# A change to a kernel

A Trainium2 kernel in raw Bass. Each change is traced through the code before it is run; then its result is given, and at the end why.

## The inputs

From the reference program:

~~~python
D_MODEL = 2048
BATCH = 1
SEQ = 256
DEPTH = 2
DEC_BATCH = 8
DEC_SEQ = 8
PAST_LEN = 2048
PAGE_SIZE = 128
N_A = DEPTH // 2
N_B = DEPTH - N_A
CONV_CH = D_MODEL
CONV_W = 3
N_HEADS = 16
N_KV = 4
GRP = N_HEADS // N_KV
HEAD_DIM = D_MODEL // N_HEADS
N_BRANCH = 3
BLK = 64
N_SEL = 16
WINDOW = 512
Q_BLK = 64
ROPE_THETA = 10000.0
EPS = 1e-6
NEG = -1e30
FORCE = 1e3
kernel_name = 'yoco_shortconv_nsa_step'
_drawn_inputs = setup_inputs
def setup_inputs(seed: int = 0) -> dict:
    key = jax.random.key(seed)
    ks = jax.random.split(key, 18)
    n_pages = PAST_LEN // PAGE_SIZE
    n_used = DEC_BATCH * n_pages
    n_pool = n_used + max(1, n_used // 4)
    win_buf = min(WINDOW, PAST_LEN)
    HD = N_HEADS * HEAD_DIM
    def nrm(k, shape, scale=1.0):
        return jax.random.normal(k, shape, jnp.float32) * scale
    return {
        'x_prompt': nrm(ks[0], (BATCH, SEQ, D_MODEL)),
        'x_sample': nrm(ks[1], (DEC_BATCH, DEC_SEQ, D_MODEL)),
        'state_conv': nrm(ks[2], (N_A, DEC_BATCH, CONV_W - 1, CONV_CH)),
        'cache_kv': nrm(ks[3], (n_pool, PAGE_SIZE, 4, N_KV, HEAD_DIM)),
        'state_win': nrm(ks[4], (DEC_BATCH, win_buf, 2, N_KV, HEAD_DIM)),
        'page_table': jax.random.permutation(ks[5], n_pool)[:n_used].reshape(DEC_BATCH, n_pages).astype(jnp.int32),
        'g_a': 1.0 + nrm(ks[6], (N_A, D_MODEL), 0.02),
        'w_in_a': nrm(ks[7], (N_A, D_MODEL, 4 * CONV_CH), D_MODEL ** -0.5),
        'conv_w': nrm(ks[8], (N_A, CONV_W, CONV_CH), CONV_W ** -0.5),
        'w_out_a': nrm(ks[9], (N_A, CONV_CH, D_MODEL), CONV_CH ** -0.5),
        'g_kv': 1.0 + nrm(ks[10], (D_MODEL,), 0.02),
        'w_kv': nrm(ks[11], (D_MODEL, N_BRANCH * 2 * N_KV * HEAD_DIM), D_MODEL ** -0.5),
        'g_k': 1.0 + nrm(ks[12], (N_BRANCH, HEAD_DIM), 0.02),
        'w_cmp': (1.0 + nrm(ks[13], (BLK, 2, N_KV), 0.1)) / BLK,
        'g_b': 1.0 + nrm(ks[14], (N_B, D_MODEL), 0.02),
        'w_qz': nrm(ks[15], (N_B, D_MODEL, 4 * HD + N_BRANCH * N_HEADS), D_MODEL ** -0.5),
        'g_q': 1.0 + nrm(ks[16], (N_B, HEAD_DIM), 0.02),
        'w_out_b': nrm(ks[17], (N_B, HD, D_MODEL), HD ** -0.5),
    }
def setup_inputs(seed=0):
    import zlib
    import numpy as np
    out = dict(_drawn_inputs(seed))
    spreads = {}
    factors = {'cache_kv': 3.613, 'g_kv': 2.858, 'g_k': 4.137, 'w_cmp': 8.0, 'g_b': 8.0, 'g_q': 8.0}
    for name, (base, spread) in spreads.items():
        noise = np.random.default_rng([zlib.crc32(name.encode()), seed]).standard_normal(out[name].shape)
        drawn = base * np.exp(spread * noise) if base else spread * noise
        out[name] = __import__('jax').numpy.asarray(drawn.astype(out[name].dtype))
    for name, factor in factors.items():
        out[name] = (out[name] * factor).astype(out[name].dtype)
    return out
~~~

## The kernel

This version passes the check below. Parts that the changes do not touch are left out, as marked.

~~~python
from contextlib import ExitStack
import numpy as np
import concourse.bass as bass
import concourse.mybir as mybir
F32 = mybir.dt.float32
FR = mybir.dt.float32r
BF16 = mybir.dt.bfloat16
I32 = mybir.dt.int32
ACT = mybir.ActivationFunctionType
ALU = mybir.AluOpType
AX = mybir.AxisListType
P = 128
D = 2048
KT = D // P
NP = 256
B, T = 8, 8
NS = B * T
NT = NP + NS
H, G = 16, 4
HD = 128
PAST, PAGE, BLK, WIN = 2048, 128, 64, 512
N_SEL = 16
NPG = PAST // PAGE
NBK = PAST // BLK
PBK = NP // BLK
MID = NBK - 2
KEEP = N_SEL - 3
EPS = 1e-6
NEG = -1e30
SCALE = HD ** -0.5
UNIT = 256
GATES = 3 * H
WS = 4
WSZ = KT // 4 * UNIT
GK = 2
GSZ = GK * UNIT
GPS = WSZ // GSZ
HS = 4
HALF = KT // 2 // GK
ZS = 2
CS = 2
CPG = 4
GROUPS = NPG // CPG
VS = 5
VSZ = 2 * G * HD
TOK = ((0, P), (P, P), (NP, NS))
class Chain:
    def __init__(self, eng, sem):
        self.eng, self.sem, self.base, self.n = eng, sem, 0, 0
    def __call__(self, ins):
        self.n += 1
        ins.then_inc(self.sem, 1)
        self.eng.wait_ge(self.sem, self.base + self.n)
    def enter(self, i, per):
        self.start, self.per = self.base + self.n, per
        self.base, self.n = i * per + self.start, 0
    def leave(self, trips):
        assert self.n == self.per, (self.n, self.per)
        self.base, self.n = self.start + trips * self.per, 0
T_USES = ([("keys", c, g) for c in range(2) for g in range(G)] + [("probs_win", 0, 0)]
          + [("keys", c, g) for c in range(2, 5) for g in range(G)]
          + [("probs_sel", c, 0) for c in range(4)] + [("probs_new", 0, 0)]
          + [("prompt", c, 0) for c in range(3)] + [("prompt_cmp", 0, 0)])
NTU = len(T_USES)
assert NTU % 2 == 0
CHUNKS = 1 + PAST // 512
NSU = CHUNKS + 4
NMU = 11
KEY_USE = (0, 2, 4, 8, 10)
VWIN_USE, VSEL_USE, V_USES = 6, 12, 20
def build(nc, ins, consts, outs, scratch):
    (x_prompt, x_sample, state_conv, cache_kv, state_win, page_table, g_a, w_in_a, conv_w, w_out_a,
     g_kv, w_kv, g_k, w_cmp, g_b, w_qz, g_q, w_out_b) = ins
    y_p, y_s, conv_p, conv_s, rows_p, rows_s, win_p, win_s = outs
    gates_dram, x1_dram = scratch
    with ExitStack() as ctx:
        def sem(name):
            return ctx.enter_context(nc.semaphore(name))
        ps = ctx.enter_context(nc.psum_tensor("ps", [P, 8, 512], F32))
        def sb(name, *shape, dt=F32):
            return ctx.enter_context(nc.sbuf_tensor(name, [P, *shape], dt))
        ident, ones, group, causal = (sb(n, P) for n in ("ident", "ones", "group", "causal"))
        cosT, sinT = sb("cosT", NT), sb("sinT", NT)
        newmask = sb("newmask", B, NS)
        winmask = sb("winmask", T)
        tri = sb("tri", MID, MID, dt=BF16)
        pcmask, pckeep = sb("pcmask", 2, PBK), sb("pckeep", 2, PBK)
        vecT = sb("vecT", 100)
        w8 = sb("w8", 2, G, 2 * NBK - 2)
        w2 = w8[:, :, :, NBK - 2:NBK]
        own = sb("own", P)
        ptab = sb("ptab", B * NPG, dt=I32)
        pcvT = sb("pcvT", G, PBK)
        kcT, vcN = sb("kcT", B, P), sb("vcN", B, HD)
        WRING = 7168
# ... lines 96 to 99 left out
        BIG = 30480
        big = sb("big", BIG)
        class Region:
            def __init__(self, lo, hi):
                self.at, self.hi = lo, hi
            def take(self, *shape):
                n = int(np.prod(shape))
                v = big[:, self.at:self.at + n]
                self.at += n
                assert self.at <= self.hi, ("region", self.at, self.hi)
                if len(shape) > 1:
                    names = "abcd"[:len(shape)]
                    v = v.rearrange(f"p ({' '.join(names)}) -> p {' '.join(names)}", **dict(zip(names, shape)))
                return v
# ... lines 114 to 117 left out
        VLO = WSZ + 2048
        assert ZS * GSZ <= WSZ and VLO + (VS - 1) * VSZ <= WRING and VLO + VSZ >= WS * WSZ
        vslot = [wring[:, VLO + s * VSZ:VLO + (s + 1) * VSZ].rearrange("p (k c) -> p k c", k=2) for s in range(VS - 1)]
        XLO = BIG - KT * NT
# ... lines 122 to 133 left out
        HEADS = tmp.at
# ... lines 135 to 141 left out
        yT = early.take(KT, NT)
        pgs = early.take(CS, CPG, 2 * G * HD)
        pg = [pgs[:, s] for s in range(CS)]
        xin = big[:, KT * NT:KT * NT + 3 * D].rearrange("p (t d) -> p t d", t=3)
        cpad = early.take(2, NP + 2)
        spad = early.take(2, B, T + 2)
        csb = early.take(2, NT)
        ssum = big[:, early.at:early.at + 4 * NT].rearrange("p (q t) -> p q t", q=4)
        ez, bc = (early.take(2, NT) for _ in range(2))
# ... lines 151 to 155 left out
        vecs, stin = small[:, 0:P], small[:, P:P + D]
        trif = small[:, P + D:P + D + MID * MID].rearrange("p (j i) -> p j i", i=MID)
        crow = pgs[:, 0].rearrange("p t c -> p (t c)")[:, 0:D]
        hnf = [early.take(GK, NT) for _ in range(4)]
# ... lines 160 to 162 left out
        LATE = main.at
        KTb = main.take(G, 512)
        Pp = KTb.rearrange("p g k -> p (g k)")[:, 0:4 * 384].rearrange("p (a q) -> p a q", a=4)
        S = main.take(WIN + NS + PAST + NS)
        PT = [main.take(4, P) for _ in range(2)]
# ... lines 168 to 178 left out
        msb = main.take(P)
        pcm, psc, bmask = main.take(P), main.take(NBK), main.take(NBK)
        pcT = main.take(H * T)
        pcTp = main.take(2, NP)
# ... lines 183 to 191 left out
        WN, SL, SN = WIN, WIN + NS, WIN + NS + PAST
        CS_BANKS = (5, 6, 7, 3)
        KT_BANKS, VT_BANKS = (2, 3, 1), (6, 7, 0)
        x_in, misc_in, consts_in = [sem("x_in0"), sem("x_in1")], sem("misc_in"), sem("consts_in")
        w2_zero, w2_done, consts_used = sem("w2_zero"), sem("w2_done"), sem("consts_used")
        tp_full, tpd_free, tpa_free = sem("tp_full"), sem("tpd_free"), sem("tpa_free")
# ... lines 198 to 206 left out
        c_out, h_used, e_out, zc_used, b_used, y_out = (sem(n) for n in (
            "c_out", "h_used", "e_out", "zc_used", "b_used", "y_out"))
# ... lines 209 to 212 left out
        dchain, achain = sem("dchain"), sem("achain")
# ... lines 214 to 230 left out
        U_MIX, U_KV, U_QUERY, U_OUT = 64, 80, 104, 120
        G_Z = U_OUT * HALF
        ZG = 3 * KT // GK
        G_OUT = G_Z + B * ZG
        HDALL = H * HD
        def wload(sp, w, half, col, use, n):
            col = sp.snap(col)
            for q in range(2):
                s, row = (2 * n + q) % WS, (2 * half + q) * D // 4
                sp.wait_ge(split_out, use * HALF + GPS * (q + 1))
                sp.sem_inc(wait_carrier, 1)
                sp.dma_start(slot[s], w[row:row + D // 4, bass.ds(col, UNIT)]
                             .rearrange("(k p) c -> p k c", p=P)).then_inc(w_full[s], 16)
        def empty_t(eng, copy, n, i):
            kind, c, g = T_USES[n]
            bank = 4 + n % 2
            if kind == "keys":
                eng.wait_ge(*((s_full, i * NSU + c) if c else (m_full, i * NMU + 1)))
            eng.wait_ge(t_full, i * NTU + n + 1)
            four = ps[:, bank, :].rearrange("p (a q) -> p a q", a=4)
            if kind == "keys":
                ins = copy(KTb[:, g, :], ps[:, bank, :])
            elif kind in ("probs_win", "probs_sel"):
                ins = copy(PT[c % 2], four)
            elif kind == "probs_new":
                ins = copy(PTn[0:NS, 0, :], ps[0:NS, bank, 0:P])
            elif kind == "prompt":
                ins = copy(Pp[:, :, c * P:(c + 1) * P], four)
            else:
                ins = copy(pcTp[0:PBK], ps[0:PBK, bank, :].rearrange("p (t q) -> p t q", t=2))
            ins.then_inc(t_free, 1)
        NORM_A, MIXED, NORM_KV, NORM_B, GATED = range(1, 6)
        RAWS = (NORM_A, NORM_KV, NORM_B)
        PIECES = KT // GK
        piece = lambda q: slice(GK * q, GK * q + GK)
        def normed(buf):
            return lambda q: [((slice(None), piece(q)), buf[q % len(buf)])]
        def mixed(q):
            return [((slice(None), piece(q)), yT[:, piece(q)])]
        def gated(q):
            return [((slice(None), piece(q), slice(0, NP)), qP[:, piece(q)]),
                    ((slice(None), piece(q), slice(NP, NT)), oTs[:, piece(q)])]
        SMAX, SSUM = 52, 56
        N_CONSTS = 13
        block = ctx.enter_context(nc.Block())
        @block.sync
        def _(sp):
            sp.dma_start(ident[:], consts["ident"]).then_inc(x_in[0], 16)
            for half in range(2):
                cols = slice(half * D // 2, (half + 1) * D // 2)
                for tt, (t0, n) in enumerate(TOK[:2]):
                    sp.dma_start(xin[:, tt, cols], x_prompt[0, t0:t0 + n, cols]).then_inc(x_in[half], 16)
                sp.dma_start(xin[0:NS, 2, cols], x_sample.rearrange("b t d -> (b t) d")[:, cols]).then_inc(x_in[half], 16)
            sp.dma_start(ones[:], consts["ones"]).then_inc(x_in[1], 16)
            sp.dma_start(vecs[0:16, :], g_a.rearrange("l (k p) -> (l k) p", p=P)).then_inc(misc_in, 16)
            sp.dma_start(vecs[16:32, :], g_kv.rearrange("(k p) -> k p", p=P)).then_inc(misc_in, 16)
            sp.dma_start(vecs[32:48, :], g_b.rearrange("l (k p) -> (l k) p", p=P)).then_inc(misc_in, 16)
            sp.dma_start(vecs[48:96, :], conv_w.rearrange("l w (k p) -> (l w k) p", p=P)).then_inc(misc_in, 16)
            sp.dma_start(vecs[96:99, :], g_k).then_inc(misc_in, 16)
            sp.dma_start(vecs[99:100, :], g_q).then_inc(misc_in, 16)
            sp.dma_start(stin[0:2 * B, :], state_conv.rearrange("l b w d -> (l b w) d")).then_inc(misc_in, 16)
            for half in range(2):
                wload(sp, w_in_a[0], half, D, half, half)
            for t, name in ((group, "group"), (causal, "causal"), (cosT, "cosT"), (sinT, "sinT"),
                            (newmask, "newmask"), (winmask, "winmask"), (trif, "tri"), (pcmask, "pcmask"), (pckeep, "pckeep"),
                            (own, "own")):
                sp.dma_start(t[:] if t is not trif else t, consts[name]).then_inc(consts_in, 16)
            sp.dma_start(ptab[0:1, :], page_table.rearrange("(o b) n -> o (b n)", o=1)).then_inc(consts_in, 16)
            for lo in (0, BLK):
                sp.dma_start(csb[lo:lo + BLK, 0, 0:2 * G], w_cmp.rearrange("l c g -> l (c g)")).then_inc(consts_in, 16)
            sp.wait_ge(consts_in, 16 * N_CONSTS)
            def conv_step(i, first):
                for n in range(8):
                    quarter, half = (1, 2, 3, 0)[n // 2], n % 2
                    if not (first and n < 2):
                        wload(sp, w_in_a[0], half, i * UNIT + quarter * D, i * 8 + n, n)
                    if first and n == 0:
                        sp.wait_ge(tp_full, KT)
                    if n % 2 == 0:
                        q = n // 2
                        for k in range(CPG):
                            page = sp.value_load(ptab[0:1, bass.ds(i * NPG + q * CPG + k, 1)], min_val=0, max_val=cache_kv.shape[0] - 1)
                            if k == 0:
                                sp.wait_ge(pg_used, i * GROUPS + q + 1)
                            sp.dma_start(pg[q % CS][:, k, :], cache_kv[bass.ds(page, 1), :, 0:2].rearrange(
                                "o l c g d -> (o l) (c g d)")).then_inc(pg_full[q % CS], 16)
            conv_step(0, True)
            with sp.Fori(1, B) as i:
                conv_step(i, False)
            with sp.Fori(0, 2) as i:
                for n in range(8):
                    wload(sp, w_out_a[0], n % 2, i * (4 * UNIT) + n // 2 * UNIT, i * 8 + U_MIX + n, n)
            def window_copy(b):
                sp.dma_start(win_s[bass.ds(b, 1), 0:WIN - T].rearrange("o l c g d -> o (l c g d)"),
                             state_win[bass.ds(b, 1), T:WIN].rearrange("o l c g d -> o (l c g d)")).then_inc(wcopy, 16)
            sp.dma_start(wgt, w_qz[0, :, 4 * HDALL:4 * HDALL + GATES].rearrange("(k p) c -> p k c", p=P)).then_inc(wg_in, 16)
            with sp.Fori(0, 3) as i:
                for n in range(8):
                    wload(sp, w_kv, n % 2, i * (8 * HD) + n // 2 * UNIT, i * 8 + U_KV + n, n)
                    if n % 4 == 3:
                        window_copy(i * 2 + n // 4)
            with sp.Fori(0, 2) as i:
                for n in range(8):
                    wload(sp, w_qz[0], n % 2, i * (4 * UNIT) + n // 2 * UNIT, i * 8 + U_QUERY + n, n)
                window_copy(i + 6)
            def zload(i, use):
                u, kk, s = use // 8, use % 8, use % ZS
                col = sp.snap(i * UNIT + (1 + u) * HDALL)
                sp.wait_ge(split_out, i * ZG + (G_Z + WS * GPS - ZS + use + 1))
                sp.dma_start(zslot[s], w_qz[0, kk * GK * P:(kk + 1) * GK * P, bass.ds(col, UNIT)]
                             .rearrange("(k p) c -> p k c", p=P)).then_inc(z_full[s], 16)
            def vload(i, use, first, window, chunk, part, which):
# ... lines 343 to 351 left out
                for k in range(2):
                    j = 4 * chunk + 2 * part + k
                    if window:
                        src = state_win[bass.ds(i, 1), j * P:(j + 1) * P, which].rearrange("o l g d -> (o l) (g d)")
                    else:
                        page = sp.value_load(ptab[0:1, bass.ds(i * NPG + j, 1)], min_val=0, max_val=cache_kv.shape[0] - 1)
                        src = cache_kv[bass.ds(page, 1), :, 2 + which].rearrange("o l g d -> (o l) (g d)")
# ... lines 359 to 362 left out
            def gload(i, u):
                row = sp.snap(i * 2 + u * H)
                if u or not isinstance(i, int):
                    sp.wait_ge(gb_used, i * 3 + u)
                sp.dma_start(gbc, gates_dram[bass.ds(row, 2), :].rearrange("(o h) t -> o h t", o=1)
                             .to_broadcast([P, 2, NT])).then_inc(gb_full, 16)
            def main_step(i, first):
                for c in range(CHUNKS):
# ... lines 371 to 392 left out
            def out_load(i, n, first):
# ... lines 394 to 396 left out
                for q in range(2):
                    s, row, col = (2 * n + q) % WS, (2 * (n % 2) + q) * D // 4, i * 4 * UNIT + n // 2 * UNIT
                    if first and n == 0 and q == 0:
                        sp.wait_ge(split_out, G_OUT + WS * GPS)
                    elif first and n == 0:
                        sp.wait_ge(t_full, (B - 1) * NTU + NTU - 1)
                    elif not first or n > 1:
                        sp.wait_ge(split_out, G_OUT + (i * 8 + n) * HALF + GPS * (q + 1))
                    sp.dma_start(slot[s], w_out_b[0, row:row + D // 4, col:col + UNIT]
                                 .rearrange("(k p) c -> p k c", p=P)).then_inc(w_full[s], 16)
            for i in range(2):
# ... lines 408 to 416 left out
        def _(pool):
# ... lines 418 to 432 left out
            def rest_of(g, raw, h):
                pool.wait_ge(hi_out, g + 1)
                nc.gpsimd.tensor_tensor(w_lo[:, h], raw, as_f32(w_hi[:, h]), ALU.subtract).then_inc(split_out, 1)
            def split(g, raw, h):
                pool.wait_ge(w_used, g + 1)
                pool.sem_inc(wait_carrier, 1)
                nc.gpsimd.tensor_scalar(w_hi[:, h], raw, 1.0, 0.0, ALU.mult, ALU.add).then_inc(hi_out, 1)
                rest_of(g, raw, h)
            def rests(lo, hi):
                with pool.Fori(lo * HALF // (WS * GPS), hi * HALF // (WS * GPS)) as j:
                    for g in range(WS * GPS):
                        rest_of(j * (WS * GPS) + g, slot[g // GPS][:, g % GPS * GK:(g % GPS + 1) * GK, :], g % HS)
# ... lines 445 to 448 left out
            def zsplit(i, n):
                pool.wait_ge(z_full[n % ZS], i * (16 * ZG // ZS) + 16 * (n // ZS + 1))
                split(i * ZG + (G_Z + n), zslot[n % ZS], n % HS)
            def stage_sample(i):
                nc.gpsimd.tensor_copy(vcst, vcN[:, bass.ds(i, 1)].rearrange("p o d -> p (o d)")).then_inc(st_sample, 1)
                nc.gpsimd.tensor_copy(kcst, kcT[:, bass.ds(i, 1)].rearrange("p o n -> p (o n)")).then_inc(st_sample, 1)
                nc.gpsimd.tensor_copy(qSb, qS[:, bass.ds(i, 1), :].rearrange("p o c -> p (o c)")).then_inc(st_sample, 1)
# ... lines 456 to 493 left out
        def _(pe):
            def mm(out, lhsT, rhs, start=True, stop=True, **kw):
                return nc.tensor.matmul(out, lhsT, rhs, start=start, stop=stop, **kw)
            def tr(out, in_):
                n = in_.shape[0]
                return nc.tensor.transpose(out, in_, ident[0:n, 0:n])
# ... lines 500 to 514 left out
            def sum_partitions(n, bank):
                for q in range(4):
                    pe.wait_ge(sum_out, 4 * (n - 1) + q + 1)
                    last = mm(ps[:, bank, 0:NT], ones[:], ssum[:, q, :], start=q == 0, stop=q == 3)
                last.then_inc(sum_full, 1)
            sum_partitions(1, 4)
            def products(out, w, x, start, stop):
                (wh, wl), (xh, xl) = w, x
                mm(out, wh, xh, start=start, stop=False, skip_group_check=True)
                mm(out, wh, xl, start=False, stop=False, skip_group_check=True)
                return mm(out, wl, xh, start=False, stop=stop, skip_group_check=True)
            def granule(g, k, c):
                return w_hi[:, g % HS, k, c], w_lo[:, g % HS, k, c]
            def split_wait(g):
                pe.wait_ge(split_out, g + (WS * GPS + 1))
            def half_unit(g0, bank, half, filled=0, aside=None):
                for g in range(HALF):
                    split_wait(g0 + g)
# ... lines 533 to 542 left out
            with pe.Fori(0, B) as i:
                for n in range(8):
# ... lines 545 to 555 left out
                    if half == 0:
                        q = u
                        if q == 0:
                            pe.wait_ge(kc_out, i + 1)
                            pe.wait_ge(vc_out, i + 1)
                            pe.wait_ge(w2_done, 2)
                        pe.wait_ge(pg_full[q % CS], i * (16 * CPG * GROUPS // CS) + 16 * CPG * (q // CS + 1))
                        for k in range(CPG):
                            at = NBK - 2 - (PAGE // BLK) * (q * CPG + k)
# ... lines 565 to 589 left out
            def head_sums(q):
                pe.wait_ge(sqr_out, 2 + q + 1)
                mm(ps[:, 4, 0:NT], ones[:], sq[:, 0, :])
                mm(ps[:, 5, 0:NT], ones[:], sq[:, 1, :]).then_inc(hs_full, 1)
# ... lines 594 to 655 left out
            with pe.Fori(0, B) as i:
                t_at = [0]
                def t_bank(known_free=False):
                    n = t_at[0]
                    t_at[0] += 1
                    if not known_free:
                        pe.wait_ge(t_free, i * NTU + n + 1)
                    return 4 + n % 2
                def t_emptied(kind, c, g):
                    pe.wait_ge(t_free, i * NTU + T_USES.index((kind, c, g)) + 3)
                def m_bank(n):
                    pe.wait_ge(m_free, i * NMU + n)
                def z_part(part):
                    u, kk = part // 8, part % 8
                    if kk == 0:
                        pe.wait_ge(zu_free, i * 3 + (1 if u == 2 else 0) + 1)
                    split_wait(i * ZG + (G_Z + part))
                    for t in range(2):
                        for k in range(GK):
                            kt = kk * GK + k
                            last = products(ps[:, 2 * (u % 2) + t, 0:NT], granule(part, k, slice(t * P, (t + 1) * P)),
                                            (hn_hi[:, kt, :], hn_lo[:, kt, :]), kt == 0, kt == KT - 1)
                    last.then_inc(w_used, 1)
                def keys(c, g):
                    for h in range(2):
                        use = KEY_USE[c] + h
                        if g == 0:
                            pe.wait_ge(v_full[use % VS], i * (32 * V_USES // VS) + 32 * (use // VS + 1))
                    bank = t_bank()
                    for p in range(4):
                        last = tr(ps[:, bank, p * P:(p + 1) * P], vslot[(KEY_USE[c] + p // 2) % VS][:, p % 2, g * HD:(g + 1) * HD])
                        if g == G - 1 and p == 1:
                            last.then_inc(v_used, 1)
                    last.then_inc(t_full, 1)
                def scores(c):
                    pe.wait_ge(s_free, i * NSU + c + 1)
                    for g in range(G):
                        t_emptied("keys", c, g)
                        last = mm(ps[32 * g:32 * g + 32, 6, :], qSb[:, 32 * g:32 * g + 32], KTb[:, g, :])
                        if g == 0:
                            last.then_inc(v_used, 1)
                    last.then_inc(s_full, 1)
                def pv(use, probs, start, last_chunk=False):
                    for p in range(4):
                        s = (use + p // 2) % VS
                        if p == 3 and last_chunk:
                            t_emptied("probs_new", 0, 0)
                        if p % 2 == 0:
                            pe.wait_ge(v_full[s], i * (32 * V_USES // VS) + 32 * ((use + p // 2) // VS + 1))
                        for g in range(G):
                            last = mm(ps[32 * g:32 * g + 32, 7, 0:HD], probs[:, p, 32 * g:32 * g + 32],
                                      vslot[s][:, p % 2, g * HD:(g + 1) * HD], start=start and p == 0, stop=False, skip_group_check=True)
                        if p % 2 == 1:
                            last.then_inc(v_used, 1)
                def pv_new(br):
                    for g in range(G):
                        last = mm(ps[32 * g:32 * g + 32, 7, 0:HD], PTn[0:NS, br, 32 * g:32 * g + 32],
                                  vts[0:NS, br, 2, g * HD:(g + 1) * HD], start=False, stop=True, skip_group_check=True)
                    last.then_inc(m_full, 1)
                def prompt_scores(qt, t):
                    pe.wait_ge(s_free, i * NSU + CHUNKS + qt * 2 + t + 1)
                    nk = (qt + 1) * P
                    for br in range(2):
                        last = mm(ps[:, 6, br * 256:br * 256 + nk], qst[:, t, qt * P:(qt + 1) * P],
                                  kTs[:, br, bass.ds(i // 2, 1), 0:nk].rearrange("p o k -> p (o k)"))
                    last.then_inc(s_full, 1)
# ... lines 722 to 777 left out
                for c in range(5):
                    if c < 4:
                        pe.wait_ge(sexp_out, i * 5 + (c + 1 if c < 3 else 5))
                    bank = t_bank(c == 4)
                    if c < 4:
                        for p in range(4):
                            last = tr(ps[:, bank, p * P:(p + 1) * P], S[:, SL + (4 * c + p) * P:SL + (4 * c + p + 1) * P])
                    else:
                        last = tr(ps[0:NS, bank, 0:P], S[:, SN:SN + NS])
                    last.then_inc(t_full, 1)
# ... lines 788 to 808 left out
                for br in range(2):
                    if br == 0:
                        m_bank(9)
                        t_emptied("prompt", 2, 0)
                    else:
                        pe.wait_ge(s_free, i * NSU + NSU + 1)
                    for t in range(2):
# ... lines 816 to 854 left out
        @block.vector
        def _(dve):
            v = nc.vector
            link = Chain(dve, dchain)
            v.memset(cpad[:, :, 0:2], 0.0)
            for kt in range(0, KT, 2):
                dve.wait_ge(tp_full, kt + 1)
                v.tensor_copy(xT[:, kt, :], ps[:, kt % 8, 0:NT]).then_inc(tpd_free, 1)
            dve.wait_ge(vec_full, 1)
            v.tensor_copy(vecT[:], ps[:, 0, 0:100]).then_inc(vec_out, 1)
            dve.wait_ge(vec_full, 2)
            v.tensor_copy(stT.rearrange("p k c -> p (k c)"), ps[:, 1, 0:2 * B * KT]).then_inc(vec_out, 1)
            def rest(q, n, src):
                dve.wait_ge(hn_hid, PIECES * (n - 1) + q + 1)
                for d, x in src(q):
                    ins = v.tensor_tensor(hn_lo[d], x, as_f32(hn_hi[d]), ALU.subtract)
                ins.then_inc(hn_out, 1)
            def scale_rows(n, gcol, buf):
                for q in range(PIECES + 2):
                    if q >= 2:
                        rest(q - 2, n, normed(buf))
                    if q >= PIECES:
                        continue
                    if q >= len(buf):
                        dve.wait_ge(hn_out, PIECES * (n - 1) + q - len(buf) + 1)
                    for kt in range(GK * q, GK * q + GK):
                        ins = v.scalar_tensor_tensor(out=buf[q % len(buf)][:, kt % GK, :], in0=xT[:, kt, :],
                                                     scalar=vecT[:, gcol + kt:gcol + kt + 1], in1=rstd, op0=ALU.mult, op1=ALU.mult)
                    ins.then_inc(hn_raw, 1)
            def sum_squares(n, q):
                dve.wait_ge(sq_out, 4 * (n - 1) + q + 1)
                v.tensor_reduce(ssum[:, bass.ds(q, 1), :].rearrange("p o t -> p (o t)"),
                                xsq[:, bass.ds(q * 4, 4), :].rearrange("p k t -> p t k"), AX.X, ALU.add).then_inc(sum_out, 1)
            def norm(n, bank, gcol, filling):
                dve.wait_ge(sum_full, n)
                v.tensor_scalar(rstd, ps[:, bank, 0:NT], 1.0 / D, EPS, ALU.mult, ALU.add).then_inc(var_out, 1)
                dve.wait_ge(sd_out, n)
                link(v.reciprocal(rstd, rstd))
                scale_rows(filling, gcol, hnf)
            for q in range(4):
                sum_squares(1, q)
            dve.wait_ge(vec_out, 2)
            norm(1, 4, 0, NORM_A)
            dve.wait_ge(consts_in, 16 * N_CONSTS)
            dve.wait_ge(w2_zero, 1)
            for n, lo in enumerate((0, BLK)):
                v.tensor_copy(w2[lo:lo + BLK, :, :, n].rearrange("p c g -> p (c g)"), csb[lo:lo + BLK, 0, 0:2 * G]).then_inc(w2_done, 1)
            v.tensor_copy(tri[:], trif).then_inc(consts_used, 1)
            with dve.Fori(0, B) as i:
                link.enter(i, 6)
                done = lambda u: dve.wait_ge(w_used, (i * 8 + (1 + 2 * u + 2)) * HALF)
                done(1)
                dve.wait_ge(c_out, i + 1)
                v.tensor_tensor(cpad[:, :, 2:], csb[:, :, 0:NP], ps[:, 2:4, 0:NP], ALU.mult)
                for t in range(2):
                    ins = v.tensor_tensor(spad[:, t, :, 2:], csb[:, t, NP:NT].rearrange("p (b s) -> p b s", b=B),
                                          ps[:, 2 + t, NP:NT].rearrange("p (b s) -> p b s", b=B), ALU.mult)
                ins.then_inc(h_used, 1)
                for t in range(2):
                    ins = v.tensor_copy(spad[:, t, :, 0:2], stT[:, bass.ds(i * 2 + t, 1), :].rearrange("p o (b w) -> p (o b) w", w=2))
                link(ins)
                v.tensor_copy(cso[:, bass.ds(i * 2, 2), 0:2], cpad[:, :, NP:NP + 2])
                for t in range(2):
                    v.tensor_copy(cso[:, bass.ds(i * 2 + t, 1), 2:].rearrange("p o (b w) -> p (o b) w", w=2), spad[:, t, :, T:T + 2])
                for w in range(3):
                    for t in range(2):
                        tap = vecT[:, bass.ds(i * 2 + (48 + w * KT + t), 1)]
                        for o, a in ((bc[:, t, 0:NP], cpad[:, t, w:w + NP]),
                                     (bc[:, t, NP:NT].rearrange("p (b s) -> p b s", b=B), spad[:, t, :, w:w + T])):
                            if w == 0:
                                ins = v.tensor_scalar(o, a, tap, None, ALU.mult)
                            else:
                                ins = v.scalar_tensor_tensor(out=o, in0=a, scalar=tap, in1=o, op0=ALU.mult, op1=ALU.add)
                    link(ins)
                done(2)
                dve.wait_ge(e_out, i + 1)
                link(v.tensor_scalar(ez, ez, 1.0, None, ALU.add))
                link(v.reciprocal(ez, ez))
                ins = v.tensor_tensor(ez, ez, ps[:, 0:2, 0:NT], ALU.mult)
                ins.then_inc(zc_used, 1)
                dve.wait_ge(pg_used, i * GROUPS + (CS + GROUPS))
                v.tensor_copy(kcs, ps[:, 6, 0:HD]).then_inc(kc_out, 1)
                done(3)
                ins = v.tensor_tensor(bc, bc, ps[:, 2:4, 0:NT], ALU.mult)
                ins.then_inc(b_used, 1)
                dve.wait_ge(b_used, i + 1 + 1)
                dve.wait_ge(zc_used, i + 1 + 1)
                v.tensor_tensor(yT[:, bass.ds(i * 2, 2), :], bc, ez, ALU.mult).then_inc(y_out, 1)
                dve.wait_ge(kct_full, i + 1)
                v.tensor_copy(kcT[:, bass.ds(i, 1)].rearrange("p o n -> p (o n)"), ps[:, 5, 0:P]).then_inc(kct_out, 1)
            link.leave(B)
            for q in range(PIECES):
                rest(q, MIXED, mixed)
            with dve.Fori(0, 2) as i:
                for u in range(4):
                    dve.wait_ge(w_used, (i * 8 + (1 + U_MIX + 2 * u + 2)) * HALF)
                    x = xT[:, bass.ds(i * 8 + 2 * u, 2), :]
                    v.tensor_tensor(x, x, ps[:, 2 * (u % 2):2 * (u % 2) + 2, 0:NT], ALU.add).then_inc(x1_out, 1)
                    if u % 2 == 1:
                        sum_squares(2, i * 2 + u // 2)
            norm(2, 4, KT, NORM_KV)
            def head_norm(q, gain, outs_, before):
                dve.wait_ge(hs_full, q + 1)
                v.tensor_scalar(rs, ps[:, 4:6, 0:NT], 1.0 / HD, EPS, ALU.mult, ALU.add).then_inc(hv_out, 1)
                dve.wait_ge(hsd_out, q + 1)
                link(v.reciprocal(rs, rs))
                link(v.scalar_tensor_tensor(out=kn, in0=raw, scalar=gain, in1=rs, op0=ALU.mult, op1=ALU.mult))
                two = lambda a: a.unsqueeze(1).to_broadcast([a.shape[0], 2, NT])
                v.tensor_tensor(ra, kn, two(cosT[:]), ALU.mult)
                v.tensor_tensor(sq[0:64], kn[64:128], two(sinT[64:128]), ALU.mult)
                link(v.tensor_tensor(sq[64:128], kn[0:64], two(sinT[0:64]), ALU.mult))
                before()
                for o, sel in outs_[:-1]:
                    v.tensor_tensor(o, sel(ra), sel(sq), ALU.add)
                o, sel = outs_[-1]
                v.tensor_tensor(o, sel(ra), sel(sq), ALU.add).then_inc(rope_out, 1)
            with dve.Fori(0, 3) as i:
                link.enter(i, 6)
                for gp in range(2):
                    def before(gp=gp):
                        if gp == 0:
                            dve.wait_ge(kcp_out, i + 1)
                            dve.wait_ge(kt_full, i * 3 + 1)
# ... lines 978 to 988 left out
            dve.wait_ge(ge_out, 1)
            v.tensor_scalar(gd[0:GATES], gd[0:GATES], 1.0, None, ALU.add).then_inc(gd_out, 1)
            with dve.Fori(0, 2) as i:
                link.enter(i, 12)
                for u in range(4):
                    h = i * 8 + 2 * u
                    outs_ = [(qP[:, bass.ds(h, 2), :], lambda a: a[:, :, 0:NP])]
                    for t in range(2):
                        outs_.append((qS[:, :, bass.ds((h + t) * T, T)],
                                      lambda a, t=t: a[:, t, NP:NT].rearrange("p (b s) -> p b s", b=B)))
                    head_norm(i * 4 + 6 + u, vecT[:, 99:100], outs_, lambda: None)
            link.leave(2)
            dve.wait_ge(pv_full, 1)
# ... lines 1002 to 1006 left out
            PER_MAIN = 28
            with dve.Fori(0, B) as i:
                link.enter(i, PER_MAIN)
                st = lambda a, n=1: stat[:, a:a + n]
                def m_copy(n, out, in_):
                    dve.wait_ge(m_full, i * NMU + n + 1)
                    v.tensor_copy(out, in_).then_inc(m_free, 1)
                    dve.wait_ge(m_free, i * NMU + n + 1)
                def negmax(a, src):
                    link(v.tensor_reduce(st(a), src, AX.X, ALU.max, negate=True))
                    return v.tensor_scalar(st(a), st(a), SCALE, None, ALU.mult)
                def normalise(a, probs):
                    link(v.reciprocal(st(a + 2), st(a + 1)))
                    return v.tensor_scalar(probs, probs, st(a + 2), None, ALU.mult)
                def output(n, br, total):
                    link(v.reciprocal(total, total))
                    dve.wait_ge(m_full, i * NMU + n + 1)
                    v.tensor_scalar(oS[:, br, bass.ds(i, 1), :].rearrange("p o c -> p (o c)"), ps[:, 7, 0:HD], total, None, ALU.mult).then_inc(m_free, 1)
                def z_unit(u):
                    dve.wait_ge(ze_out, i * 3 + u + 1)
                    dve.wait_ge(gb_full, i * 48 + 16 * (u + 1))
                    v.scalar_tensor_tensor(out=ezm, in0=ezm, scalar=1.0, in1=gbc, op0=ALU.add, op1=ALU.mult).then_inc(gb_used, 1)
                    dve.wait_ge(gb_used, i * 3 + u + 1)
                    link(v.reciprocal(ezm, ezm))
                    bank = 2 * (u % 2)
                    v.tensor_tensor(zgP[:, u], ezm[:, :, 0:NP], ps[:, bank:bank + 2, 0:NP], ALU.mult)
                    v.tensor_tensor(zS[:, u, bass.ds(i * 2, 2), :], ezm[:, :, NP:NT], ps[:, bank:bank + 2, NP:NT], ALU.mult).then_inc(zu_free, 1)
                def s_wait(n):
                    dve.wait_ge(s_full, i * NSU + n + 1)
                def sel_scores(c):
                    s_wait(c)
                    lo = 8 * (c - 1)
                    v.tensor_tensor(S[:, SL + lo * BLK:SL + (lo + 8) * BLK].rearrange("p (n l) -> p n l", l=BLK),
                                    ps[:, 6, :].rearrange("p (n l) -> p n l", l=BLK),
                                    bmask[:, lo:lo + 8].unsqueeze(2).to_broadcast([P, 8, BLK]), ALU.add).then_inc(s_free, 1)
                    dve.wait_ge(s_free, i * NSU + c + 2)
                    end = lo * BLK + 8 * BLK + (NS if c == 4 else 0)
                    link(v.tensor_reduce(st(SMAX + c - 1), S[:, SL + lo * BLK:SL + end], AX.X, ALU.max))
                dve.wait_ge(m_full, i * NMU + 1 + 1)
                nm = newmask[:, bass.ds(i, 1), :].rearrange("p o s -> p (o s)")
                v.tensor_tensor(msb, ps[:, 7, 0:P], own[:], ALU.add)
                v.tensor_tensor(S[:, WN:WN + NS], ps[:, 7, P:P + NS], nm, ALU.add)
                v.tensor_tensor(S[:, SN:SN + NS], ps[:, 7, P + NS:P + 2 * NS], nm, ALU.add).then_inc(m_free, 1)
                dve.wait_ge(m_free, i * NMU + 1 + 1)
                negmax(0, msb).then_inc(cexp_in, 1)
                dve.wait_ge(cexp_out, i + 1)
                normalise(0, pcm).then_inc(p_ready, 1)
                m_copy(2, psc, ps[:, 7, 0:NBK])
                m_copy(3, pcT, ps[:, 7, 0:P])
                s_wait(0)
                v.tensor_tensor(S[:, 0:T], ps[:, 6, 0:T], winmask[:], ALU.add)
                v.tensor_copy(S[:, T:WIN], ps[:, 6, T:WIN]).then_inc(s_free, 1)
                dve.wait_ge(s_free, i * NSU + 2)
# ... lines 1060 to 1069 left out
                link(v.tensor_reduce(bmask[:, 1:1 + MID], gt, AX.X, ALU.add))
                v.tensor_scalar(bmask[:, 1:1 + MID], bmask[:, 1:1 + MID], float(KEEP), NEG, ALU.is_ge, ALU.mult).then_inc(rank_out, 1)
                dve.wait_ge(rank_out, i + 1)
                sel_scores(1)
# ... lines 1074 to 1082 left out
                def prompt_scores(qt, t):
                    s_wait(CHUNKS + 2 * qt + t)
                    bank = ps[:, 6, :].rearrange("p (a k) -> p a k", a=2)
                    if qt:
                        v.tensor_copy(Sp[:, qt, 2 * t:2 * t + 2, 0:P], bank[:, :, 0:P])
                    v.tensor_tensor(Sp[:, qt, 2 * t:2 * t + 2, qt * P:(qt + 1) * P], bank[:, :, qt * P:(qt + 1) * P],
                                    causal[:].unsqueeze(1).to_broadcast([P, 2, P]), ALU.add).then_inc(s_free, 1)
                def prompt_max(qt):
                    dve.wait_ge(s_free, i * NSU + CHUNKS + 2 * qt + 3)
                    link(v.tensor_reduce(st(16 + 4 * qt, 4), Sp[:, qt, :, 0:(qt + 1) * P], AX.X, ALU.max, negate=True))
                    v.tensor_scalar(st(16 + 4 * qt, 4), st(16 + 4 * qt, 4), SCALE, None, ALU.mult).then_inc(pexp_in, 1)
                def prompt_scale(qt):
                    dve.wait_ge(pexp_out, i * 3 + qt + 1)
                    link(v.reciprocal(st(32 + 4 * qt, 4), st(24 + 4 * qt, 4)))
                    a = Sp[:, qt, :, 0:(qt + 1) * P]
                    v.tensor_tensor(a, a, st(32 + 4 * qt, 4).unsqueeze(2).to_broadcast([P, 4, (qt + 1) * P]), ALU.mult).then_inc(pp_ready, 1)
                dve.wait_ge(m_full, i * NMU + 7 + 1)
                four = lambda a: a.unsqueeze(2).to_broadcast([P, 4, PBK])
                mask = lambda a: a[:].unsqueeze(2).to_broadcast([P, 2, 2, PBK])
                pcs4 = pcs.rearrange("p (q t) n -> p q t n", t=2)
                v.tensor_tensor(pcs4, ps[:, 7, 0:4 * PBK].rearrange("p (q t n) -> p q t n", q=2, t=2), mask(pcmask), ALU.add).then_inc(m_free, 1)
                dve.wait_ge(m_free, i * NMU + 7 + 1)
                prompt_scores(0, 0)
# ... lines 1106 to 1117 left out
                link(v.tensor_tensor(pcs, pcs, four(st(48, 4)), ALU.mult))
                v.tensor_tensor(pcs4, pcs4, mask(pckeep), ALU.mult).then_inc(pp_ready, 1)
                z_unit(2)
                dve.wait_ge(sexp_out, i * 5 + 5)
# ... lines 1122 to 1124 left out
                for n, br in ((9, 1), (10, 2), (11, 0)):
                    dve.wait_ge(m_full, i * NMU + n + 1)
                    pso = ps[:, 6 if n == 10 else 7, :].rearrange("p (t q) -> p t q", t=2)
                    v.tensor_tensor(o if n == 9 else otmp, zgP[:, br], pso, ALU.mult).then_inc(m_free, 1)
                    dve.wait_ge(m_free, i * NMU + n + 1)
                    if n > 9:
# ... lines 1131 to 1133 left out
            def gate(q):
                heads, cols = slice(4 * q, 4 * q + 4), slice(4 * q * T, (4 * q + 4) * T)
                for br in range(3):
# ... lines 1137 to 1142 left out
                    if br == 1:
                        link(v.tensor_tensor(oTs[:, heads], oTs[:, heads], oadd[:, heads], ALU.add))
                v.tensor_tensor(oTs[:, heads], oTs[:, heads], oadd[:, heads], ALU.add).then_inc(ots_out, 1)
                dve.wait_ge(ots_out, q + 1)
            gate(0)
# ... lines 1148 to 1152 left out
        def _(act):
# ... lines 1154 to 1158 left out
            def lead_w(i, before, lo, hi):
                for g in range(lo, hi):
                    if g % GPS == 0:
                        act.wait_ge(w_full[g // GPS % WS], i * (16 * 32 // (WS * GPS)) + 16 * ((before + g) // (WS * GPS) + 1))
                    act.wait_ge(w_used, i * 32 + (before + g + 1))
                    s.copy(w_hi[:, g % HS], slot[g // GPS % WS][:, g % GPS * GK:(g % GPS + 1) * GK, :]).then_inc(hi_out, 1)
            def lead(n, src, ready=None, beside=lambda q: None):
                for q in range(PIECES):
                    if ready:
                        act.wait_ge(*ready(q))
                    for d, x in src(q):
                        ins = s.copy(hn_hi[d], x)
                    ins.then_inc(hn_hid, 1)
                    beside(q)
            def raws(n):
                return lambda q: (hn_raw, PIECES * RAWS.index(n) + q + 1)
            def square(q):
                s.activation(xsq[:, bass.ds(q * 4, 4), :], xT[:, bass.ds(q * 4, 4), :], ACT.Square).then_inc(sq_out, 1)
            def norm(n):
                act.wait_ge(var_out, n)
                s.activation(rstd, rstd, ACT.Sqrt).then_inc(sd_out, 1)
# ... lines 1180 to 1186 left out
            with act.Fori(0, B) as i:
# ... lines 1188 to 1190 left out
                act.wait_ge(h_used, i + 1)
                s.copy(csb, ps[:, 0:2, 0:NT]).then_inc(c_out, 1)
                lead_w(i, 0, 12, 28)
                act.wait_ge(w_used, (i * 8 + (1 + 6)) * HALF)
# ... lines 1195 to 1210 left out
            at = U_KV * HALF
            lead(NORM_KV, normed(hnf), raws(NORM_KV), lambda q: lead_w(0, at, q + 2, q + 3) if q >= 2 else None)
            for n in range(4):
                act.wait_ge(cs_full, n + 1)
# ... lines 1215 to 1219 left out
            def squares(q, use, bank):
                act.wait_ge(w_used, use * HALF)
                act.wait_ge(rope_out, q + 1)
                s.copy(raw, ps[:, bank:bank + 2, 0:NT])
                s.activation(sq, ps[:, bank:bank + 2, 0:NT], ACT.Square).then_inc(sqr_out, 1)
            def root(q):
                act.wait_ge(hv_out, q + 1)
                s.activation(rs, rs, ACT.Sqrt).then_inc(hsd_out, 1)
            for i in range(3):
                lead_w(i, at, HS if i else PIECES + 2, 12)
                squares(i * 2, i * 8 + (1 + U_KV + 2), 0)
                lead_w(i, at, 12, 16)
# ... lines 1232 to 1255 left out
            for br in range(3):
                for c, src in ((0, kto), (1, vto)):
                    if br < 2:
# ... lines 1259 to 1261 left out
                        act.dma_start(ds_, src[0:NS, br, 2, :]).then_inc(kv_store, 16)
                    else:
                        dp = win_p[0, :, c].rearrange("(t p) g d -> p t (g d)", p=P)
                        act.dma_start(dp, src[:, br, 0:2, :]).then_inc(kv_store, 16)
                        act.dma_start(win_s[:, WIN - T:WIN, c].rearrange("b t g d -> b t (g d)"), src[0:NS, br, 2, :]).then_inc(kv_store, 16)
            for i in range(2):
# ... lines 1268 to 1272 left out
                for u in range(4):
                    squares(i * 4 + 6 + u, i * 8 + (1 + U_QUERY + 2 * u + 2), 2 * (u % 2))
                    lead_w(i, at, 8 * u + 12, min(8 * u + 15, 32 if last else 32 + HS))
                    root(i * 4 + 6 + u)
                    lead_w(i, at, 8 * u + 15, min(8 * u + 20, 32 if last else 32 + HS))
            act.wait_ge(kv_store, 16 * 12)
            act.wait_ge(rope_out, 15)
# ... lines 1280 to 1284 left out
                def empty(lo, hi):
                    for n in range(lo, hi):
                        if T_USES[n][0] == "probs_win":
                            act.wait_ge(rank_out, i + 1)
                        empty_t(act, s.copy, n, i)
                def exp_z(u):
                    act.wait_ge(w_used, i * ZG + (HS + G_Z + 8 * u + 8))
                    act.wait_ge(zu_free, i * 3 + u + 1)
                    s.activation(ezm, ps[:, 2 * (u % 2):2 * (u % 2) + 2, 0:NT], ACT.Exp, scale=-1.0).then_inc(ze_out, 1)
                def exp_prompt(qt, lo=0, hi=4):
                    act.wait_ge(pexp_in, i * 3 + qt + 1)
                    for a in range(lo, hi):
                        x = Sp[:, qt, a, 0:(qt + 1) * P]
                        ins = s.activation(x, x, ACT.Exp, bias=st(16 + 4 * qt + a), scale=SCALE, accum_out=st(24 + 4 * qt + a))
                    if hi == 4:
                        ins.then_inc(pexp_out, 1)
# ... lines 1301 to 1315 left out
                empty(21, 22)
                exp_prompt(0)
                empty(22, 23)
                exp_prompt(1, 0, 2)
                empty(23, 24)
                exp_prompt(1, 2, 4)
                exp_z(2)
                empty(24, 25)
                act.wait_ge(pexp_in, i * 3 + 3)
                s.activation(pcs, pcs, ACT.Exp, scale=SCALE).then_inc(pexp_out, 1)
                empty(25, NTU)
            act.wait_ge(m_free, B * NMU + 1)
            act.wait_ge(w_used, HS + G_OUT)
            lead(GATED, gated, lambda q: (ots_out, q // 2 + 1))
            for n in range(8):
                act.wait_ge(y_full, n + 1)
                if n >= 2:
                    act.wait_ge(y_stored[n % 2], 32 * (n // 2))
                for tt, (t0, nt) in enumerate(TOK):
                    ins = s.copy(ysb[n % 2][0:nt, tt, :], ps[0:nt, 3 * (n % 2) + tt, 0:UNIT])
                ins.then_inc(y_free, 1)
                act.wait_ge(y_free, 2 + n + 1)
                cols = slice(n * UNIT, (n + 1) * UNIT)
                act.dma_start(y_p[0, :, cols].rearrange("(t p) c -> p t c", p=P), ysb[n % 2][:, 0:2, :]).then_inc(y_stored[n % 2], 16)
                act.dma_start(y_s[:, :, cols].rearrange("b t c -> (b t) c"), ysb[n % 2][0:NS, 2, :]).then_inc(y_stored[n % 2], 16)
_INS = ['x_prompt', 'x_sample', 'state_conv', 'cache_kv', 'state_win', 'page_table', 'g_a', 'w_in_a', 'conv_w', 'w_out_a',
        'g_kv', 'w_kv', 'g_k', 'w_cmp', 'g_b', 'w_qz', 'g_q', 'w_out_b']
_OUTS = [(1, NP, D), (B, T, D), (1, 1, 2, D), (1, B, 2, D), (1, NP, 4, G, HD), (B, T, 4, G, HD), (1, NP, 2, G, HD),
         (B, WIN, 2, G, HD)]
def tables():
    f = np.float32
    half = HD // 2
    inv = (10000.0 ** (-np.arange(half) / half)).astype(f)
    pos = np.concatenate([np.arange(NP), np.tile(PAST + np.arange(T), B)]).astype(f)
    ang = (pos[None, :] * inv[:, None]).astype(np.float64)
    row, t = np.arange(P), np.arange(P) % T
    new_b, new_t = np.arange(NS) // T, np.arange(NS) % T
    ok_new = (new_b[None, None] == np.arange(B)[None, :, None]) & (new_t[None, None] <= t[:, None, None])
    blk_end = np.arange(PBK) * BLK + BLK - 1
    ok_cmp = blk_end[None, None] <= row[:, None, None] + P * np.arange(2)[None, :, None]
    hide = lambda ok: np.where(ok, 0.0, NEG).astype(f)
    j = np.arange(MID)
    return {
        "ident": np.eye(P, dtype=f),
        "ones": np.ones((P, P), f),
        "own": hide(row[:, None] // 32 == row[None] // NBK),
        "group": ((row[:, None] // 32 == row[None] // 32) & (t[:, None] == t[None])).astype(f),
        "causal": hide(row[None] <= row[:, None]),
        "cosT": np.tile(np.cos(ang), (2, 1)).astype(f),
        "sinT": np.concatenate([np.sin(ang), -np.sin(ang)]).astype(f),
        "newmask": hide(ok_new),
        "winmask": hide(np.arange(T)[None] > t[:, None]),
        "tri": np.tile((j[None] < j[:, None]).astype(f)[None], (P, 1, 1)),
        "pcmask": hide(ok_cmp),
        "pckeep": ok_cmp.astype(f),
    }
def kernel(**inputs):
    import concourse.bacc as bacc
    from concourse.bass_utils import run_bass_kernel_spmd
    nc = bacc.Bacc("TRN2", target_bir_lowering=False, num_devices=1, dynamic_dma_scratch_size=1024)
    arrays, ins = {}, []
    for name in _INS:
        a = np.ascontiguousarray(inputs[name])
        arrays[f"in_{name}"] = a
        ins.append(nc.dram_tensor(f"in_{name}", a.shape, mybir.dt.from_np(a.dtype), kind="ExternalInput").ap())
    consts = {}
    for name, a in tables().items():
        arrays[f"table_{name}"] = a
        consts[name] = nc.dram_tensor(f"table_{name}", a.shape, F32, kind="ExternalInput").ap()
    outs = [nc.dram_tensor(f"out_{n}", shape, F32, kind="ExternalOutput").ap() for n, shape in enumerate(_OUTS)]
    scratch = [nc.dram_tensor("gates", (GATES, NT), F32, kind="Internal").ap(),
               nc.dram_tensor("x1", (P, KT * NT), F32, kind="Internal").ap()]
    build(nc, ins, consts, outs, scratch)
    r = run_bass_kernel_spmd(nc, [arrays], core_ids=[0])
    return tuple(r.results[0][f"out_{n}"] for n in range(len(_OUTS)))
~~~

## The check

Each version is built for the chip and then run in the instruction-level simulator with its race detector on. The run must end, and the outputs must be finite and agree with the reference within bounds. A version can fail by a data race, a semaphore race, a deadlock, NaN or inf, wrong values, a read of memory that it has not written, or a refusal by the build. The simulator fills memory that was never written with NaN and refuses most reads of bytes that still belong to an earlier tile.

## Change 1, to the kernel above

~~~diff
--- before.py
+++ after.py
@@ -40,6 +40,7 @@
 ZS = 2
 CS = 2
 CPG = 4
+TPP = CPG * PAGE // P
 GROUPS = NPG // CPG
 VS = 5
 VSZ = 2 * G * HD
@@ -293,8 +294,8 @@
                 wload(sp, w_in_a[0], half, D, half, half)
             for t, name in ((group, "group"), (causal, "causal"), (cosT, "cosT"), (sinT, "sinT"),
                             (newmask, "newmask"), (winmask, "winmask"), (trif, "tri"), (pcmask, "pcmask"), (pckeep, "pckeep"),
-                            (own, "own")):
-                sp.dma_start(t[:] if t is not trif else t, consts[name]).then_inc(consts_in, 16)
+                            (csb[:, 1, 0:P // (BLK // TPP)], "inblk")):
+                sp.dma_start(t if name in ("tri", "inblk") else t[:], consts[name]).then_inc(consts_in, 16)
             sp.dma_start(ptab[0:1, :], page_table.rearrange("(o b) n -> o (b n)", o=1)).then_inc(consts_in, 16)
             for lo in (0, BLK):
                 sp.dma_start(csb[lo:lo + BLK, 0, 0:2 * G], w_cmp.rearrange("l c g -> l (c g)")).then_inc(consts_in, 16)
@@ -897,6 +898,10 @@
             norm(1, 4, 0, NORM_A)
             dve.wait_ge(consts_in, 16 * N_CONSTS)
             dve.wait_ge(w2_zero, 1)
+            pair = csb[:, 1, 0:2 * G].rearrange("p (g n) -> p g n", n=2)
+            link(v.tensor_tensor(csb[:, 1, 2 * G:3 * G], pair[:, :, 0], pair[:, :, 1], ALU.add))
+            link(v.tensor_scalar(own[:].rearrange("p (g n) -> p g n", n=NBK), csb[:, 1, 2 * G:3 * G].unsqueeze(2).to_broadcast([P, G, NBK]),
+                                 -NEG, NEG, ALU.mult, ALU.add))
             for n, lo in enumerate((0, BLK)):
                 v.tensor_copy(w2[lo:lo + BLK, :, :, n].rearrange("p c g -> p (c g)"), csb[lo:lo + BLK, 0, 0:2 * G]).then_inc(w2_done, 1)
             v.tensor_copy(tri[:], trif).then_inc(consts_used, 1)
@@ -1358,7 +1363,7 @@
     return {
         "ident": np.eye(P, dtype=f),
         "ones": np.ones((P, P), f),
-        "own": hide(row[:, None] // 32 == row[None] // NBK),
+        "inblk": (row[:, None] // (BLK // TPP) == np.arange(P // (BLK // TPP))[None]).astype(f),
         "group": ((row[:, None] // 32 == row[None] // 32) & (t[:, None] == t[None])).astype(f),
         "causal": hide(row[None] <= row[:, None]),
         "cosT": np.tile(np.cos(ang), (2, 1)).astype(f),
~~~

### Trace

1. The hunks in order.
 - Hunk 1 adds the constant `TPP = CPG * PAGE // P`.
 - Hunk 2 replaces the load of `own` by a load of table `inblk` into `csb[:, 1, 0:P // (BLK // TPP)]`, on `consts_in`, and picks the destination form by name.
 - Hunk 3 adds two linked vector instructions after the `consts_in` and `w2_zero` waits: a sum into `csb[:, 1, 8:12]`, then an affine write of `own`. It touches `dchain`.
 - Hunk 4 replaces table `own` by `inblk`.

2. Shapes. TPP = 4*128//128 = 4, so BLK//TPP = 16 and P//16 = 8. The table is [128, 8] float32, with entry (r, m) = 1 when r//16 == m. The destination `csb[:, 1, 0:8]` is [128, 8]. Both sides agree, and `kernel` declares every table from its own shape. `csb` is already an access pattern, so taking `t` without `[:]` is right for it, and `trif` keeps its old form.

3. Does the constant count still hold? The tuple has group, causal, cosT, sinT, newmask, winmask, tri, pcmask, pckeep, inblk: 10. With `ptab` and two `w_cmp` loads it is 13, matching `N_CONSTS = 13` and a wait at 208. Every one of those DMAs must finish for 208, so no partial count can satisfy it.

4. Values. `pair` views columns 0..7 as [P, 4, 2], which matches 2*G = 8. Row 0 has m = 0, so the sum is [1,0,0,0]. Row 31: m = 1, g = 0, same sum. Row 70: m = 4, g = 2. Row 127: m = 7, g = 3. The sum is therefore 1 exactly where r//32 == g. Then `-NEG, NEG, ALU.mult, ALU.add` gives 1*1e30 - 1e30 = 0 and 0*1e30 - 1e30 = -1e30. Both immediates round to the same magnitude, so the zero is exact. With NBK = 2048//64 = 32, columns 32g..32g+31 take group g's value: the old `row[:, None] // 32 == row[None] // NBK` mask, all 128 columns written.

5. Operand legality. The sum reads two SBUF inputs, both starting at partition 0, with step 2, and writes four separate columns. The affine instruction reads [P, 4, 32] with a zero step and writes [P, 4, 32] of `own`; source and destination are different tensors. Immediates are fp32. Nothing here touches PSUM.

6. Could the second vector instruction read a stale sum? The Trainium skill on the vector engine warns that its drain does not make a same-engine read-after-write safe. Here `link` attaches an increment and executes `self.eng.wait_ge(self.sem, self.base + self.n)`. `norm(1, ...)` used link value 1; the new ones wait for 2 and 3. Each predecessor has completed before the next starts.

7. Does the chain survive two more links? They lie outside the loop. `enter` takes `self.start = self.base + self.n` = 3, then base = 6i + 3: at i=0 the first wait is 4, at i=7 it is 46. The body still counts 6 links, so the assertion in `leave` holds and base becomes 51.

8. Does something else own `csb[:, 1]` while the DMA lands? `csb` is its own take, with plane 1 starting 320 floats after plane 0. `ssum`, `ez`, `bc` start at the `early.at` that follows it. `xin` ends at 5120+6144 = 11264. `yT` and `pgs` alone use 5120+8192 floats before `cpad`, so `csb` begins at 13312+516+160 = 13988 or later. `w_cmp` writes plane 0, columns 0..7, disjoint bytes. The `small` placement is left out and cannot be checked.

9. Is the first scalar-engine overwrite, `s.copy(csb, ps[:, 0:2, 0:NT])`, ordered behind the new reads? The initial release of `h_used` is left out. The new instructions have completed, through `link`, before either `w2_done` increment is issued. PE waits `pe.wait_ge(w2_done, 2)` in its first conv unit, ahead of later products and their `w_used` counts, and the plane-0 reads need the same protection later in program order. Any order that covers those covers these.

10. Who reads `own`? The printed reader is `v.tensor_tensor(msb, ps[:, 7, 0:P], own[:], ALU.add)`, on the vector engine, long after the linked write. No printed engine writes `own` elsewhere. The added work waits only on its own instructions, so `w2_done` and `consts_used` are merely later and no cycle arises.

11. Weighing. The mask comes out identical, counts agree and the chain stays consistent. The riskiest access is the new use of `csb[:, 1]` as staging, closed by the `consts_in` wait of 208 before it and by the links ahead of `w2_done` after it. The remainder is the unseen `small` layout. The forecast is a pass.

Verdict before the run: it passes the check (chance of passing: 91 in 100).

### Result

The version passed the check. It also gave the right result on a Trainium2 chip.

## Why change 1 passed

A near version failed with a data race:

~~~text
RaceCondition: Single-core race (core 0)
WRITE(big) without proper synchronization with prior op READ(big) which is DVE instruction #44, but this WRITE is only synchronized with DVE instructions through #43.
Prior Instruction I-8261 : DVE TensorTensor out=[dt.float32@big_set+14316:[[30480, 128], [1, 4]]] in=[dt.float32@big_set+14308:[[30480, 128], [2, 4]], dt.float32@big_set+14309:[[30480, 128], [2, 4]]] op=AluOpType.add  update:S[dchain]++1
Current Instruction I-9494 : ACT TensorCopy wait:S[h_used]>=R[Activation_tmp_9491] out=[dt.float32@big_set+13988:[[30480, 128], [1, 640]]] in=[dt.float32@ps_set:[[4096, 128], [512, 2], [1, 320]]]  update:S[c_out]++1
~~~

From that version to this one:

~~~diff
--- before.py
+++ after.py
@@ -899,10 +899,10 @@
             dve.wait_ge(consts_in, 16 * N_CONSTS)
             dve.wait_ge(w2_zero, 1)
+            pair = csb[:, 1, 0:2 * G].rearrange("p (g n) -> p g n", n=2)
+            link(v.tensor_tensor(csb[:, 1, 2 * G:3 * G], pair[:, :, 0], pair[:, :, 1], ALU.add))
+            link(v.tensor_scalar(own[:].rearrange("p (g n) -> p g n", n=NBK), csb[:, 1, 2 * G:3 * G].unsqueeze(2).to_broadcast([P, G, NBK]),
+                                 -NEG, NEG, ALU.mult, ALU.add))
             for n, lo in enumerate((0, BLK)):
                 v.tensor_copy(w2[lo:lo + BLK, :, :, n].rearrange("p c g -> p (c g)"), csb[lo:lo + BLK, 0, 0:2 * G]).then_inc(w2_done, 1)
-            pair = csb[:, 1, 0:2 * G].rearrange("p (g n) -> p g n", n=2)
-            link(v.tensor_tensor(csb[:, 1, 2 * G:3 * G], pair[:, :, 0], pair[:, :, 1], ALU.add))
-            v.tensor_scalar(own[:].rearrange("p (g n) -> p g n", n=NBK), csb[:, 1, 2 * G:3 * G].unsqueeze(2).to_broadcast([P, G, NBK]),
-                            -NEG, NEG, ALU.mult, ALU.add)
             v.tensor_copy(tri[:], trif).then_inc(consts_used, 1)
             with dve.Fori(0, B) as i:
~~~

The change stages `inblk` in `csb[:, 1]`, a buffer that the scalar engine overwrites whole with `s.copy(csb, ps[:, 0:2, 0:NT])`. The easiest break is that copy landing while the vector engine still reads the staged table.

In this version both new instructions are wrapped in `link` and stand before the copies that end in `.then_inc(w2_done, 1)`. PE waits `pe.wait_ge(w2_done, 2)`, so whatever is ordered behind PE's later counts is also ordered behind those two reads. The exact hop to ACT passes through partly left-out lines.

The near version placed the sum after the `w2_done` copies. Its message shows ACT writing 640 floats at 13988, which covers the read at 14308 (13988 + 320, plane 1). ACT is synchronised through DVE #43 only, while the sum is #44. #43 is likely the second `w2` copy. The sum's `dchain` increment there held back only the vector engine; nothing carried it to ACT. The unlinked `tensor_scalar` after it, which also reads `csb[:, 1]`, was likely exposed too; the message does not name it.

The rule comes from the message and the code: a cross-engine signal covers only the instructions ordered before its increment.

The trace in hindsight. The forecast was right. Step 9 decided it: it found the ACT overwrite, the `w2_done` route through PE, and the `link` waits that finish both reads before either increment. The near version's message names that same hazard. Step 8's "13988 or later" recounts as 5120 + 8192 + 516 + 160 = 13988, the address in the message. Step 7's 4, 46 and 51 and step 3's 208 also recount. Step 8 left the `small` layout open and step 9 the first `h_used` release; both rested on left-out lines, and the passing run settles them for the simulator. The result separately reports a right result on the chip.

To carry over. When a setup step borrows a buffer that another engine later overwrites, check that its last read completes before the increment that engine is ordered behind. A chain semaphore waited on only by the reading engine does not release the buffer.
